# A change to a kernel

A Trainium2 kernel in Tile. Each change is traced through the code before it is run; then its result is given, and at the end why.

## The inputs

From the reference program:

~~~python
D_MODEL = 1024
BATCH = 1
SEQ = 1024
DEPTH = 2
DEC_BATCH = 8
DEC_SEQ = 8
PAST_LEN = 8192
PAGE_SIZE = 128
N_EVEN = (DEPTH + 1) // 2
N_ODD = DEPTH // 2
CONV_A_DIM = 512
CONV_A_WIDTH = 31
LN_EPS = 1e-5
RET_HEADS = 4
RET_QK_DIM = 128
RET_V_DIM = 128
RET_QK = RET_HEADS * RET_QK_DIM
RET_DIM = RET_HEADS * RET_V_DIM
RET_CHUNK = 128
ROPE_BASE = 10000.0
GN_EPS = 1e-5
IN_AB_DIM = 2 * CONV_A_DIM + 2 * RET_QK + 2 * RET_DIM
SPLIT_AB = (CONV_A_DIM, 2 * CONV_A_DIM, 2 * CONV_A_DIM + RET_QK, 2 * CONV_A_DIM + 2 * RET_QK, 2 * CONV_A_DIM + 2 * RET_QK + RET_DIM)
MIX_AB_DIM = CONV_A_DIM + RET_DIM
LRU_DIM = 1024
LRU_BLOCKS = 8
LRU_BLOCK = LRU_DIM // LRU_BLOCKS
LRU_CONV_WIDTH = 4
LRU_C = 8.0
FFN_DIM = 2816
FFN_CONV_WIDTH = 3
RMS_EPS = 1e-6
kernel_name = "hybrid_conformerconv_retention_rglru_convffn_step"
~~~

The reference program's inputs, by name, type and shape:

~~~text
x_prompt: float32 [1, 1024, 1024]
x_sample: float32 [8, 8, 1024]
state_conv_a: float32 [1, 8, 30, 512]
state_ret: float32 [1, 8, 4, 128, 128]
state_lru_conv: float32 [1, 8, 3, 1024]
state_lru_h: float32 [1, 8, 1024]
state_ffn_conv: float32 [2, 8, 2, 5632]
norm_mix: float32 [2, 1024]
norm_ffn: float32 [2, 1024]
norm_final: float32 [1024]
w_in_ab: float32 [1, 1024, 3072]
conv_a_w: float32 [1, 31, 512]
conv_a_b: float32 [1, 512]
ln_a_g: float32 [1, 512]
ln_a_b: float32 [1, 512]
gn_ret_g: float32 [1, 512]
w_out_ab: float32 [1, 1024, 1024]
w_in_c: float32 [1, 1024, 2048]
conv_c_w: float32 [1, 4, 1024]
conv_c_b: float32 [1, 1024]
w_lru_a: float32 [1, 8, 128, 128]
b_lru_a: float32 [1, 1024]
w_lru_x: float32 [1, 8, 128, 128]
b_lru_x: float32 [1, 1024]
lru_lambda: float32 [1, 1024]
w_out_c: float32 [1, 1024, 1024]
w_ffn_up: float32 [2, 1024, 5632]
ffn_conv_w: float32 [2, 3, 5632]
ffn_conv_b: float32 [2, 5632]
w_ffn_down: float32 [2, 2816, 1024]
~~~

## The kernel

This version passes the check below. Parts that the changes do not touch are left out, as marked.

~~~python
from contextlib import ExitStack
import concourse.bass as bass
import concourse.tile as tile
from concourse import mybir
from concourse._compat import with_exitstack
F32 = mybir.dt.float32
F32R = mybir.dt.float32r
AF = mybir.ActivationFunctionType
ALU = mybir.AluOpType
AX = mybir.AxisListType
P = 128
KD = 8
NP = 1024
NS = 64
NT = NP + NS
TT = [(0, 384), (384, 384), (768, 320)]
NFF = 22
EPS_RMS = 1e-6
EPS_LN = 1e-5
PAR = {}
_off = 0
for _name, _cols in (
    ("nmix0", 8), ("nffn0", 8), ("nmix1", 8), ("nffn1", 8), ("nfin", 8),
    ("ca_w", 31 * 4), ("ca_b", 4), ("ln_g", 4), ("ln_b", 4), ("gn_g", 4),
    ("cc_w", 4 * 8), ("cc_b", 8), ("ba", 8), ("bx", 8), ("lam", 8),
    ("fw0", 3 * 44), ("fb0", 44), ("fw1", 3 * 44), ("fb1", 44),
):
    PAR[_name] = _off
    _off += _cols
NPAR = _off
RC_TRI, RC_SM, RC_QD, RC_COL = 0, 128, 192, 192 + 512
NRC = RC_COL + 16
def weight_order():
# ... lines 34 to 36 left out
    for h in range(4):
        o += [("ab", 12 + h), ("ab", 16 + h), ("ab", 8 + h)]
        if h < 2:
            o += [("ab", 2 + h), ("ab", 6 + h)]
        else:
            o += [("ab", 20 + 2 * (h - 2)), ("ab", 21 + 2 * (h - 2))]
    o += [("oabB", 2), ("oabB", 3), ("oabA", 2), ("oabA", 3)] + [("oab", m) for m in range(4)]
    o += ffn_order(0)
    o += [("c", 8), ("c", 9), ("c", 0)]
    for i in range(1, 8):
        if i + 1 < 8:
            o.append(("c", 8 + i + 1))
        o.append(("c", i))
    o += [("oc", m) for m in range(8)]
    o += ffn_order(1)
    return o
def ffn_order(l):
    o = []
    for p in range(NFF):
        o += [("up%d" % l, p), ("up%d" % l, NFF + p)]
        if p % 2 == 0 and 2 <= p <= NFF - 4:
            o += [("dn%d" % l, p - 2), ("dn%d" % l, p - 1)]
    o += [("dn%d" % l, q) for q in range(NFF - 4, NFF)]
    return o
ORDER = weight_order()
@with_exitstack
def hybrid_step(ctx: ExitStack, tc: tile.TileContext, I, O):
    nc = tc.nc
    gammas = [1.0 - 2.0 ** (-5.0 - h) for h in range(4)]
    const = ctx.enter_context(tc.tile_pool(name="const", bufs=1))
    big = ctx.enter_context(tc.tile_pool(name="big", bufs=1))
    wpool = ctx.enter_context(tc.tile_pool(name="wpool", bufs=5))
    rawp = ctx.enter_context(tc.tile_pool(name="rawp", bufs=2))
    tmpp = ctx.enter_context(tc.tile_pool(name="tmpp", bufs=5))
    small = ctx.enter_context(tc.tile_pool(name="small", bufs=2))
    mmp = ctx.enter_context(tc.tile_pool(name="mmp", bufs=6, space=bass.MemoryType.PSUM))
    axp = ctx.enter_context(tc.tile_pool(name="axp", bufs=2, space=bass.MemoryType.PSUM))
    dramp = ctx.enter_context(tc.tile_pool(name="dramp", bufs=1, space=bass.MemoryType.DRAM))
    par = const.tile([P, NPAR], F32, name="par")
    ident = const.tile([P, P], F32, name="ident")
    epst = const.tile([P, 3], F32, name="epst")
    X = big.tile([P, KD, NT], F32, name="X")
    HH = big.tile([P, KD, NT], F32R, name="HH")
    HL = big.tile([P, KD, NT], F32R, name="HL")
    def pc(name, j):
        c = PAR[name] + j
        return par[:, c:c + 1]
    state = {"loaded": 0, "next": 0}
    wtiles = {}
    def load_to(n):
        while state["loaded"] < min(n, len(ORDER)):
            i = state["loaded"]
            raw = rawp.tile([P, 1024], F32, tag="raw", name="raw")
            nc.sync.dma_start(raw, I["w"][i])
            ws = wpool.tile([P, 2, KD, P], F32R, tag="ws", name="ws")
            whi = ws[:, 0].rearrange("p k f -> p (k f)")
            nc.scalar.activation(whi, raw, AF.Copy)
            nc.vector.tensor_tensor(ws[:, 1].rearrange("p k f -> p (k f)"), raw, whi.bitcast(F32), ALU.subtract)
            wtiles[i] = ws
            state["loaded"] += 1
    def get_w(key, ahead=4):
        i = state["next"]
        assert ORDER[i] == key, (ORDER[i], key)
        state["next"] += 1
        load_to(i + 1 + ahead)
        return wtiles.pop(i)
    def mm_tile(w, t):
        t0, n = TT[t]
        ps = mmp.tile([P, 512], F32, tag="mm", name="mm")
        last = KD - 1
        for k in range(KD):
            nc.tensor.matmul(ps[:, :n], w[:, 0, k], HH[:, k, t0:t0 + n], start=(k == 0), stop=False)
            nc.tensor.matmul(ps[:, :n], w[:, 0, k], HL[:, k, t0:t0 + n], start=False, stop=False)
            nc.tensor.matmul(ps[:, :n], w[:, 1, k], HH[:, k, t0:t0 + n], start=False, stop=(k == last))
        return ps
    def mm_group(ws, t):
        t0, n = TT[t]
        pss = [mmp.tile([P, 512], F32, tag="mm", name="mm") for _ in ws]
        for k in range(KD):
            for w, ps in zip(ws, pss):
                nc.tensor.matmul(ps[:, :n], w[:, 0, k], HH[:, k, t0:t0 + n], start=(k == 0), stop=False)
                nc.tensor.matmul(ps[:, :n], w[:, 1, k], HH[:, k, t0:t0 + n], start=False, stop=False)
                nc.tensor.matmul(ps[:, :n], w[:, 0, k], HL[:, k, t0:t0 + n], start=False, stop=(k == KD - 1))
        return pss
    def split(hi, lo, src):
        nc.scalar.activation(hi, src, AF.Copy)
        nc.vector.tensor_tensor(lo, src, hi.bitcast(F32), ALU.subtract)
    def rstd_bcast(acc, n, scale, eps_col):
        offs = [c * P for c in range(n // P)]
        if n % P:
            offs.append(n - P)
        nch = len(offs)
        pss = axp.tile([P, 512], F32, tag="ax", name="ax")
        for c, o in enumerate(offs):
            nc.tensor.transpose(pss[:, c * P:(c + 1) * P], acc[:, o:o + P], ident)
        r = small.tile([P, 4], F32, tag="r", name="r")
        nc.vector.tensor_reduce(r[:, :nch], pss[:, :nch * P].rearrange("p (c f) -> p c f", f=P), AX.X, ALU.add)
        nc.scalar.activation(r[:, :nch], r[:, :nch], AF.Sqrt, bias=epst[:, eps_col:eps_col + 1], scale=scale)
        nc.vector.reciprocal(r[:, :nch], r[:, :nch])
        psb = axp.tile([P, 512], F32, tag="ax", name="ax")
        for c, o in enumerate(offs):
            skip = 0 if c == 0 else max(0, offs[c - 1] + P - o)
            if skip:
                nc.tensor.transpose(psb[:, o + skip:o + P], r[skip:P, c:c + 1].to_broadcast([P - skip, P]),
                                    ident[skip:P, skip:P])
            else:
                nc.tensor.transpose(psb[:, o:o + P], r[:, c:c + 1].to_broadcast([P, P]), ident)
        return psb
    def rmsnorm(t, g, final=False):
        t0, n = TT[t]
        if final:
            step = 2 if t == 2 else 4
        acc = tmpp.tile([P, 512], F32, tag="tmp", name="acc")
        for m in range(KD):
            if m == 0:
                nc.scalar.activation(acc[:, :n], X[:, m, t0:t0 + n], AF.Square)
            else:
                sq = tmpp.tile([P, 512], F32, tag="tmp", name="sq")
                nc.scalar.activation(sq[:, :n], X[:, m, t0:t0 + n], AF.Square)
                nc.vector.tensor_tensor(acc[:, :n], acc[:, :n], sq[:, :n], ALU.add)
        psb = rstd_bcast(acc, n, 1.0 / 1024, 0)
        for m in range(KD):
            if final:
                nc.vector.scalar_tensor_tensor(X[:, m, t0:t0 + n], X[:, m, t0:t0 + n], pc(g, m), psb[:, :n],
                                               ALU.mult, ALU.mult)
                if m % step == step - 1:
                    nc.sync.dma_start(O["y"][:, m + 1 - step:m + 1, t0:t0 + n], X[:, m + 1 - step:m + 1, t0:t0 + n])
                continue
            hn = tmpp.tile([P, 512], F32, tag="tmp", name="hn")
            nc.vector.scalar_tensor_tensor(hn[:, :n], X[:, m, t0:t0 + n], pc(g, m), psb[:, :n], ALU.mult, ALU.mult)
            split(HH[:, m, t0:t0 + n], HL[:, m, t0:t0 + n], hn[:, :n])
    spill = [dramp.tile([P, KD, TT[t][1]], F32, name="spill%d" % t) for t in range(3)]
    def spill_x(t):
        t0, n = TT[t]
        nc.sync.dma_start(spill[t], X[:, :, t0:t0 + n])
    def unspill_x(t, m0=0, nm=4):
        t0, n = TT[t]
        nc.sync.dma_start(X[:, m0:m0 + nm, t0:t0 + n], spill[t][:, m0:m0 + nm])
    def out_proj(key, norm_g):
        NE = 3
        ws = []
        for m in range(NE):
            w = get_w((key, m))
            for t in range(3):
                t0, n = TT[t]
                ps = mm_tile(w, t)
                nc.vector.tensor_tensor(X[:, m, t0:t0 + n], X[:, m, t0:t0 + n], ps[:, :n], ALU.add)
        for m in range(NE, KD):
            ws.append(get_w((key, m), ahead=KD - 1 - m))
        for t in range(3):
            t0, n = TT[t]
            for m in range(NE, KD):
                ps = mm_tile(ws[m - NE], t)
                nc.vector.tensor_tensor(X[:, m, t0:t0 + n], X[:, m, t0:t0 + n], ps[:, :n], ALU.add)
            rmsnorm(t, norm_g)
    def half_mm(w, half, q, t):
        t0, n = TT[t]
        wv = w.rearrange("p e (k c) f -> p e k c f", c=2)
        for c in range(2):
            m = 2 * q + c
            ps = mmp.tile([P, 512], F32, tag="mm", name="mm")
            for k in range(4):
                kk = 4 * half + k
                nc.tensor.matmul(ps[:, :n], wv[:, 0, k, c], HH[:, kk, t0:t0 + n], start=(k == 0), stop=False)
                nc.tensor.matmul(ps[:, :n], wv[:, 1, k, c], HH[:, kk, t0:t0 + n], start=False, stop=False)
                nc.tensor.matmul(ps[:, :n], wv[:, 0, k, c], HL[:, kk, t0:t0 + n], start=False, stop=(k == 3))
            nc.vector.tensor_tensor(X[:, m, t0:t0 + n], X[:, m, t0:t0 + n], ps[:, :n], ALU.add)
    def ffn(l, norm_next, final):
        up, dn = "up%d" % l, "dn%d" % l
        fw, fb = "fw%d" % l, "fb%d" % l
        NE = 1026 + 80
        NY = NE - 2
        with ExitStack() as es:
            fp = es.enter_context(tc.tile_pool(name="ffn%d" % l, bufs=3))
            fst = fp.tile([P, 44, 18], F32, tag="fst", name="fst", bufs=1)
            nc.sync.dma_start(fst[:, :, 2:18], I["st_ffn"][l])
            def pair(p):
                tiles = (p, NFF + p)
                Z = []
                wts = []
                for f in tiles:
                    z = fp.tile([P, NE], F32, tag="Z", name="Z", bufs=3)
# ... lines 219 to 236 left out
            def act(tiles, Z):
                Y = []
                for j, f in enumerate(tiles):
                    z = Z[j]
                    y = fp.tile([P, NY], F32, tag="Y", name="Y", bufs=2)
# ... lines 242 to 251 left out
                a = fp.tile([P, 2, NT], F32R, tag="A", name="A", bufs=4)
# ... lines 253 to 260 left out
            def down(p0, acts, last):
                nq = len(acts)
                wd = [get_w((dn, p0 + q), ahead=4) for q in range(nq)]
                order = [(t, m) for t in range(3) for m in range(KD)] if last else \
                        [(t, m) for m in range(KD) for t in range(3)]
                for t, m in order:
                    t0, n = TT[t]
                    ps = mmp.tile([P, 512], F32, tag="mm", name="mm")
                    for q in range(nq):
                        a, w = acts[q], wd[q]
                        nc.tensor.matmul(ps[:, :n], w[:, 0, m], a[:, 0, t0:t0 + n], start=(q == 0), stop=False)
                        nc.tensor.matmul(ps[:, :n], w[:, 0, m], a[:, 1, t0:t0 + n], start=False, stop=False)
                        nc.tensor.matmul(ps[:, :n], w[:, 1, m], a[:, 0, t0:t0 + n], start=False, stop=(q == nq - 1))
                    nc.vector.tensor_tensor(X[:, m, t0:t0 + n], X[:, m, t0:t0 + n], ps[:, :n], ALU.add)
                    if last and m == KD - 1:
                        rmsnorm(t, norm_next, final)
                        if not final:
                            spill_x(t)
            pend = []
            for p in range(NFF):
                tz = pair(p)
                if p % 2 == 0 and 2 <= p <= NFF - 4:
                    down(p - 2, pend, False)
                    pend = []
                pend.append(act(*tz))
            nc.sync.dma_start(O["ffn"][l], fst)
            down(NFF - 4, pend, True)
    def bass_pad(y, NY):
        b = y[:, 1026:1026 + 78]
        full = b[:, 0:70].rearrange("p (b s) -> p b s", s=10)
        ap = full[:, :, 0:8]
        new = [list(x) for x in ap.ap]
        new[1][1] = 8
        return bass.AP(tensor=ap.tensor, offset=ap.offset, ap=new)
    def even_mixer():
        with ExitStack() as es:
            ep = es.enter_context(tc.tile_pool(name="even", bufs=1))
            cs = ep.tile([P, 2, NT], F32, name="cs")
            nc.sync.dma_start(cs, I["cs"])
            rc = ep.tile([P, NRC], F32, name="rc")
            nc.sync.dma_start(rc, I["rc"])
            Qm = ep.tile([P, 8, 64], F32, name="Qm")
            nc.gpsimd.memset(Qm, 0.0)
            M = X
            def glu(i0, tmajor):
                tiles = (i0,) if not tmajor else (0, 1)
                U, US, W = {}, {}, {}
                for i in tiles:
                    U[i] = ep.tile([P, 30 + NP], F32, tag="U", name="U", bufs=2)
                    US[i] = ep.tile([P, 8, 38], F32, tag="US", name="US", bufs=2)
                    nc.gpsimd.memset(U[i][:, 0:30], 0.0)
                    nc.sync.dma_start(US[i][:, :, 0:30], I["st_conv_a"][:, i])
                    W[i] = (get_w(("ab", i), ahead=4 if i > 1 else 3 - 2 * i), get_w(("ab", 4 + i), ahead=4 if i != 0 else 2))
                for t in range(3):
                    for i in tiles:
                        t0, n = TT[t]
                        psl = mm_tile(W[i][0], t)
                        psg = mm_tile(W[i][1], t)
                        sig = tmpp.tile([P, 512], F32, tag="tmp", name="sig")
                        nc.scalar.activation(sig[:, :n], psg[:, :n], AF.Sigmoid)
                        if t < 2:
                            nc.vector.tensor_tensor(U[i][:, 30 + t0:30 + t0 + n], sig[:, :n], psl[:, :n], ALU.mult)
                        else:
                            nc.vector.tensor_tensor(U[i][:, 30 + t0:30 + NP], sig[:, :256], psl[:, :256], ALU.mult)
                            nc.vector.tensor_tensor(US[i][:, :, 30:38],
                                                    sig[:, 256:320].rearrange("p (b s) -> p b s", s=8),
                                                    psl[:, 256:320].rearrange("p (b s) -> p b s", s=8), ALU.mult)
                for i in tiles:
                    nc.sync.dma_start(O["p_conv_a"][:, i], U[i][:, NP:NP + 30])
                    nc.sync.dma_start(O["s_conv_a"][:, i], US[i][:, :, 8:38])
                    pr = tc.cur_priority
                    tc.cur_priority = pr + 600
                    cv = M[:, i, 0:NP]
                    cvs = M[:, i, NP:NT].rearrange("p (b s) -> p b s", s=8)
                    for j in range(31):
                        wj = pc("ca_w", j * 4 + i)
                        if j == 0:
                            nc.vector.tensor_scalar(cv, U[i][:, 0:NP], wj, pc("ca_b", i), ALU.mult, ALU.add)
                            nc.vector.tensor_scalar(cvs, US[i][:, :, 0:8], wj, pc("ca_b", i), ALU.mult, ALU.add)
                        else:
                            nc.vector.scalar_tensor_tensor(cv, U[i][:, j:j + NP], wj, cv, ALU.mult, ALU.add)
                            nc.vector.scalar_tensor_tensor(cvs, US[i][:, :, j:j + 8], wj, cvs, ALU.mult, ALU.add)
                    tc.cur_priority = pr
            def rope(ps, t, dst):
                t0, n = TT[t]
                sw = tmpp.tile([P, 512], F32, tag="tmp", name="sw")
                nc.scalar.activation(sw[0:64, :n], ps[64:128, :n], AF.Copy)
                nc.scalar.activation(sw[64:128, :n], ps[0:64, :n], AF.Copy)
                nc.vector.tensor_tensor(dst, ps[:, :n], cs[:, 0, t0:t0 + n], ALU.mult)
                nc.vector.tensor_tensor(sw[:, :n], sw[:, :n], cs[:, 1, t0:t0 + n], ALU.mult)
                nc.vector.tensor_tensor(dst, dst, sw[:, :n], ALU.add)
            def head_proj(h):
                K = ep.tile([P, NT], F32, tag="K", name="K", bufs=1)
                V = ep.tile([P, NT], F32, tag="V", name="V", bufs=1)
                Q = M[:, 4 + h]
                S0 = ep.tile([P, 8, P], F32, tag="S0", name="S0", bufs=1)
                nc.sync.dma_start(S0, I["st_ret"][h])
                w = get_w(("ab", 12 + h))
                for t in range(3):
                    t0, n = TT[t]
                    rope(mm_tile(w, t), t, K[:, t0:t0 + n])
                w = get_w(("ab", 16 + h))
                for t in range(3):
                    t0, n = TT[t]
                    nc.scalar.activation(V[:, t0:t0 + n], mm_tile(w, t)[:, :n], AF.Copy)
                w = get_w(("ab", 8 + h))
                for t in range(3):
                    t0, n = TT[t]
                    rope(mm_tile(w, t), t, Q[:, t0:t0 + n])
                qd = rc[:, RC_QD + h * P:RC_QD + (h + 1) * P]
                Qp = Q[:, 0:NP].rearrange("p (c i) -> p c i", i=P)
                nc.vector.tensor_tensor(Qp, Qp, qd[:, None, :].to_broadcast([P, 8, P]), ALU.mult)
                Qs = Q[:, NP:NT].rearrange("p (b s) -> p b s", s=8)
                nc.vector.tensor_tensor(Qs, Qs, qd[:, None, 0:8].to_broadcast([P, 8, 8]), ALU.mult)
                return Q, K, V, S0
            def aux():
                return axp.tile([P, 512], F32, tag="ax", name="ax")
            def retention(h, Q, K, V, S0):
                col = lambda j: rc[:, RC_COL + 4 * h + j:RC_COL + 4 * h + j + 1]
                vtm = ep.tile([P, 9, P], F32, tag="vtm", name="vtm")
                ktm = ep.tile([P, 9, P], F32, tag="ktm", name="ktm")
                scm = ep.tile([P, 9, P], F32, tag="scm", name="scm")
                S = ep.tile([P, 8, P], F32, tag="S", name="S")
                nm = small.tile([P, 9], F32, tag="nm", name="nm")
                ss = small.tile([P, 9], F32, tag="ss", name="ss")
                def center(po, c0, n, rows):
                    nmv = nm[:rows, c0:c0 + n]
                    nc.vector.tensor_reduce(nmv, po[:rows, :n * P].rearrange("p (c v) -> p c v", v=P), AX.X, ALU.add)
                    nc.vector.tensor_scalar(nmv, nmv, -1.0 / 128, None, ALU.mult)
                    for q in range(n):
                        c = c0 + q
                        nc.scalar.activation(scm[:rows, c], po[:rows, q * P:(q + 1) * P], AF.Identity,
                                             bias=nm[:rows, c:c + 1])
                        junk = tmpp.tile([P, 512], F32, tag="tmp", name="junk")
                        nc.scalar.activation(junk[:rows, :P], scm[:rows, c], AF.Square, accum_out=ss[:rows, c:c + 1])
# ... lines 396 to 455 left out
                vbd = ep.tile([64, 8, P], F32, tag="V", name="vbd", bufs=1)
# ... lines 457 to 466 left out
                rg = small.tile([P, 9], F32, tag="rg", name="rg")
# ... lines 468 to 480 left out
                nc.tensor.transpose(pt[:, 0:64], scm[:64, 8], ident[:64, :64])
                nc.scalar.activation(Q[:, NP:NT], pt[:, 0:64], AF.Copy, scale=pc("gn_g", h))
            def gate(h):
                w = get_w(("ab", 20 + h))
                for t in range(3):
                    t0, n = TT[t]
                    ps = mm_tile(w, t)
                    sg = ep.tile([P, 384], F32, tag="sg", name="sg", bufs=2)
                    nc.scalar.activation(sg[:, :n], ps[:, :n], AF.Silu)
                    nc.vector.tensor_tensor(M[:, 4 + h, t0:t0 + n], M[:, 4 + h, t0:t0 + n], sg[:, :n], ALU.mult)
            def layernorm(t):
                t0, n = TT[t]
                chunks = [(o, min(P, n - o)) for o in range(0, n, P)]
                nm = small.tile([P, 3], F32, tag="lnm", name="lnm")
                ss = small.tile([P, 3], F32, tag="lss", name="lss")
                xt = []
                for c, (o, w) in enumerate(chunks):
                    pt = aux()
                    for i in range(4):
                        nc.tensor.transpose(pt[:w, i * P:(i + 1) * P], M[:, i, t0 + o:t0 + o + w], ident)
                    x = tmpp.tile([P, 512], F32, tag="tmp", name="xt")
                    nc.scalar.activation(x[:w], pt[:w], AF.Copy, accum_out=nm[:w, c:c + 1])
                    nc.vector.tensor_scalar(nm[:w, c:c + 1], nm[:w, c:c + 1], -1.0 / 512, None, ALU.mult)
                    junk = tmpp.tile([P, 512], F32, tag="tmp", name="junk")
                    nc.scalar.activation(junk[:w], pt[:w], AF.Square, bias=nm[:w, c:c + 1], accum_out=ss[:w, c:c + 1])
                    xt.append(x)
                nf = n // P
                nc.scalar.activation(ss[:, :nf], ss[:, :nf], AF.Sqrt, bias=epst[:, 1:2], scale=1.0 / 512)
                if n % P:
                    nc.scalar.activation(ss[:64, nf:nf + 1], ss[:64, nf:nf + 1], AF.Sqrt, bias=epst[:64, 1:2],
                                         scale=1.0 / 512)
                for c, (o, w) in enumerate(chunks):
                    nc.vector.reciprocal(ss[:w, c:c + 1], ss[:w, c:c + 1])
                    nc.vector.tensor_scalar(xt[c][:w], xt[c][:w], nm[:w, c:c + 1], ss[:w, c:c + 1], ALU.add, ALU.mult)
                for i in range(4):
                    pt = aux()
                    for c, (o, w) in enumerate(chunks):
                        nc.tensor.transpose(pt[:, o:o + w], xt[c][:w, i * P:(i + 1) * P], ident[:w, :w])
                    nc.scalar.activation(M[:, i, t0:t0 + n], pt[:, :n], AF.Silu, bias=pc("ln_b", i), scale=pc("ln_g", i))
            bm = ep.tile([64, 8], F32, name="bm")
            nc.sync.dma_start(bm, I["bm"])
            glu(0, True)
            for h in range(4):
                qkv = head_proj(h)
                retention(h, *qkv)
                if h < 2:
                    glu(2 + h, False)
                else:
                    gate(2 * (h - 2))
                    gate(2 * (h - 2) + 1)
            def prep_b(t):
                t0, n = TT[t]
                for k in (4, 5, 6, 7):
                    split(HH[:, k, t0:t0 + n], HL[:, k, t0:t0 + n], M[:, k, t0:t0 + n])
            def prep_a(t):
                t0, n = TT[t]
                layernorm(t)
                for k in range(4):
                    split(HH[:, k, t0:t0 + n], HL[:, k, t0:t0 + n], M[:, k, t0:t0 + n])
            for t in range(3):
                prep_b(t)
                unspill_x(t, 4)
            for q in (2, 3):
                w = get_w(("oabB", q))
                for t in range(3):
                    half_mm(w, 1, q, t)
            for t in range(3):
                prep_a(t)
                unspill_x(t, 0)
        for q in (2, 3):
            w = get_w(("oabA", q))
            for t in range(3):
                half_mm(w, 0, q, t)
        ws = [get_w(("oab", m)) for m in range(4)]
        for t in range(3):
            t0, n = TT[t]
            for m in range(4):
                ps = mm_tile(ws[m], t)
                nc.vector.tensor_tensor(X[:, m, t0:t0 + n], X[:, m, t0:t0 + n], ps[:, :n], ALU.add)
            rmsnorm(t, "nffn0")
    def odd_mixer():
        with ExitStack() as es:
            op = es.enter_context(tc.tile_pool(name="odd", bufs=1))
            M = X
            lw = op.tile([P, 2, 2, KD, P], F32R, name="lw")
            for q in range(2):
                raw = rawp.tile([P, 1024], F32, tag="raw", name="raw")
                nc.sync.dma_start(raw, I["w_lru"][q])
                whi = lw[:, q, 0].rearrange("p k f -> p (k f)")
                nc.scalar.activation(whi, raw, AF.Copy)
                nc.vector.tensor_tensor(lw[:, q, 1].rearrange("p k f -> p (k f)"), raw, whi.bitcast(F32), ALU.subtract)
            sti = op.tile([P, KD, 32], F32, name="sti")
            nc.sync.dma_start(sti, I["st_lru"])
            sto = op.tile([P, KD, 36], F32, name="sto")
            c1 = op.tile([P, 8], F32, name="c1")
            tz = op.tile([P, 8], F32, name="tz")
            tu = op.tile([P, 8], F32, name="tu")
            tw = op.tile([P, 8], F32, name="tw")
            hb = op.tile([P, 16], F32, name="hb")
            lam = par[:, PAR["lam"]:PAR["lam"] + 8]
            v = nc.vector
            v.tensor_scalar(hb, par[:, PAR["ba"]:PAR["ba"] + 16], 0.5, None, ALU.mult)
            v.tensor_scalar(tu, lam, -1.0, None, ALU.mult)
            v.tensor_tensor(tw, tu, lam, ALU.min)
            nc.scalar.activation(tw, tw, AF.Exp)
            v.tensor_scalar(tz, tw, 2.0, None, ALU.add)
            v.reciprocal(tz, tz)
            v.tensor_tensor(tz, tz, tw, ALU.mult)
            v.tensor_tensor(tw, tz, tz, ALU.mult)
            v.tensor_scalar(c1, tw, 1.0 / 19, 1.0 / 17, ALU.mult, ALU.add)
            for q in (15, 13, 11, 9, 7, 5, 3, 1):
                v.tensor_tensor(c1, c1, tw, ALU.mult)
                v.tensor_scalar(c1, c1, 1.0 / q, None, ALU.add)
            v.tensor_tensor(c1, c1, tz, ALU.mult)
            v.tensor_scalar(tu, tu, 0.0, None, ALU.max)
            v.scalar_tensor_tensor(c1, c1, 2.0, tu, ALU.mult, ALU.add)
            v.tensor_scalar(c1, c1, -4.0, None, ALU.mult)
            NR = 3 + NP + 88
            NX = NR - 3
            def rec(i):
                R = op.tile([P, NR], F32, tag="R", name="R", bufs=2)
                Rs = R[:, 3 + NP:].rearrange("p (b s) -> p b s", s=11)
                nc.gpsimd.memset(R[:, 0:3], 0.0)
                nc.gpsimd.tensor_copy(Rs[:, :, 0:3], sti[:, i, 0:24].rearrange("p (b s) -> p b s", s=3))
                w = get_w(("c", 8 + i))
                for t in range(3):
                    t0, n = TT[t]
                    ps = mm_tile(w, t)
                    if t < 2:
                        nc.scalar.activation(R[:, 3 + t0:3 + t0 + n], ps[:, :n], AF.Copy)
                    else:
                        nc.scalar.activation(R[:, 3 + t0:3 + NP], ps[:, :256], AF.Copy)
                        nc.scalar.activation(Rs[:, :, 3:11], ps[:, 256:320].rearrange("p (b s) -> p b s", s=8), AF.Copy)
                nc.gpsimd.tensor_copy(sto[:, i, 0:3], R[:, NP:NP + 3])
                nc.gpsimd.tensor_copy(sto[:, i, 3:27].rearrange("p (b s) -> p b s", s=3), Rs[:, :, 8:11])
                xe = op.tile([P, NX], F32, tag="xe", name="xe", bufs=1)
                v.tensor_scalar(xe, R[:, 0:NX], pc("cc_w", i), pc("cc_b", i), ALU.mult, ALU.add)
                for j in range(1, 4):
                    v.scalar_tensor_tensor(xe, R[:, j:j + NX], pc("cc_w", 8 * j + i), xe, ALU.mult, ALU.add)
                xc = op.tile([P, 2, NT], F32R, tag="xc", name="xc", bufs=1)
                ts_ = sample_view(xe)
                nc.scalar.activation(xc[:, 0, :NP], xe[:, :NP], AF.Copy)
                nc.scalar.activation(xc[:, 0, NP:].rearrange("p (b s) -> p b s", s=8), ts_, AF.Copy)
                v.tensor_tensor(xc[:, 1, :NP], xe[:, :NP], xc[:, 0, :NP].bitcast(F32), ALU.subtract)
                v.tensor_tensor(xc[:, 1, NP:].rearrange("p (b s) -> p b s", s=8), ts_,
                                xc[:, 0, NP:].bitcast(F32).rearrange("p (b s) -> p b s", s=8), ALU.subtract)
                A = op.tile([P, NT], F32, tag="A", name="A", bufs=1)
                G = op.tile([P, NT], F32, tag="G", name="G", bufs=1)
                B = op.tile([P, NT], F32, tag="B", name="B", bufs=1)
                for t in range(3):
                    t0, n = TT[t]
                    for q, dst in ((0, A), (1, G)):
                        ps = axp.tile([P, 512], F32, tag="ax", name="ax")
                        nc.tensor.matmul(ps[:, :n], lw[:, q, 0, i], xc[:, 0, t0:t0 + n], start=True, stop=False)
                        nc.tensor.matmul(ps[:, :n], lw[:, q, 0, i], xc[:, 1, t0:t0 + n], start=False, stop=False)
                        nc.tensor.matmul(ps[:, :n], lw[:, q, 1, i], xc[:, 0, t0:t0 + n], start=False, stop=True)
                        nc.scalar.activation(dst[:, t0:t0 + n], ps[:, :n], AF.Tanh, bias=hb[:, 8 * q + i:8 * q + i + 1],
                                             scale=0.5)
                nc.scalar.activation(A, A, AF.Exp, bias=c1[:, i:i + 1], scale=c1[:, i:i + 1])
                nc.scalar.activation(B, A, AF.Square)
                v.tensor_scalar(B, B, 1.0, -0.25, ALU.min, ALU.mult)
                nc.scalar.activation(B, B, AF.Sqrt, bias=epst[:, 2:3])
                v.scalar_tensor_tensor(G[:, :NP], G[:, :NP], 1.0, xe[:, :NP], ALU.add, ALU.mult)
                Gs = G[:, NP:].rearrange("p (b s) -> p b s", s=8)
                v.scalar_tensor_tensor(Gs, Gs, 1.0, ts_, ALU.add, ALU.mult)
                v.tensor_tensor(G, G, B, ALU.mult)
                hs = M[:, i]
                v.tensor_tensor_scan(hs[:, :NP], A[:, :NP], G[:, :NP], 0.0, ALU.mult, ALU.add)
                for b in range(8):
                    s = slice(NP + 8 * b, NP + 8 * b + 8)
                    v.tensor_tensor_scan(hs[:, s], A[:, s], G[:, s], sti[:, i, 24 + b:25 + b], ALU.mult, ALU.add)
                nc.gpsimd.tensor_copy(sto[:, i, 27:28], hs[:, NP - 1:NP])
                nc.gpsimd.tensor_copy(sto[:, i, 28:36], hs[:, NP + 7:NT:8])
            def sample_view(xe):
                ap = xe[:, 3 + NP:3 + NP + 77].rearrange("p (b s) -> p b s", s=11)[:, :, 0:8]
                new = [list(x) for x in ap.ap]
                new[1][1] = 8
                return bass.AP(tensor=ap.tensor, offset=ap.offset, ap=new)
            def gate(i):
                w = get_w(("c", i))
                for t in range(3):
                    t0, n = TT[t]
                    ps = mm_tile(w, t)
                    sg = op.tile([P, 384], F32, tag="sg", name="sg", bufs=2)
                    nc.scalar.activation(sg[:, :n], ps[:, :n], AF.Gelu_apprx_tanh)
                    v.tensor_tensor(M[:, i, t0:t0 + n], M[:, i, t0:t0 + n], sg[:, :n], ALU.mult)
            rec(0)
            for i in range(8):
                if i + 1 < 8:
                    rec(i + 1)
                gate(i)
            nc.sync.dma_start(O["lru"], sto)
            for t in range(3):
                t0, n = TT[t]
                for k in range(KD):
                    split(HH[:, k, t0:t0 + n], HL[:, k, t0:t0 + n], M[:, k, t0:t0 + n])
                unspill_x(t, 0, KD)
        out_proj("oc", "nffn1")
    nc.sync.dma_start(par, I["par"])
    for t in range(3):
        t0, n = TT[t]
        nc.sync.dma_start(X[:, :, t0:t0 + n], I["x"][:, :, t0:t0 + n])
        if t == 0:
            nc.sync.dma_start(ident, I["ident"])
            load_to(2)
    nc.vector.memset(epst[:, 0:1], EPS_RMS)
    nc.vector.memset(epst[:, 1:2], EPS_LN)
    nc.vector.memset(epst[:, 2:3], 0.25)
    for t in range(3):
        rmsnorm(t, "nmix0")
        spill_x(t)
    even_mixer()
    ffn(0, "nmix1", False)
    odd_mixer()
    ffn(1, "nfin", True)
    assert state["next"] == len(ORDER)
_OUTS = {
    "y": (P, KD, NT),
    "p_conv_a": (P, 4, 30),
    "s_conv_a": (P, 4, 8, 30),
    "p_ret": (4, P, P),
    "s_ret": (4, P, 8, P),
    "lru": (P, KD, 36),
    "ffn": (2, P, 44, 18),
}
def _constants():
# ... lines 707 to 709 left out
    pos = np.concatenate([np.arange(NP), np.tile(8192 + np.arange(8), 8)]).astype(f32)
    ang = (inv[:, None] * pos[None, :]).astype(np.float64)
    cos, sin = np.cos(ang).astype(f32), np.sin(ang).astype(f32)
    cs = np.stack([np.concatenate([cos, cos]), np.concatenate([-sin, sin])], 1)
    rc = np.zeros((P, NRC), f32)
    i = np.arange(P)
    rc[:, RC_TRI:RC_TRI + P] = i[None, :] >= i[:, None]
    s = np.arange(64)
    rc[:64, RC_SM:RC_SM + 64] = (s[None, :] >= s[:, None]) & (s[None, :] // 8 == s[:, None] // 8)
    scale = 128.0 ** -0.5
    for h in range(4):
        g = 1.0 - 2.0 ** (-5.0 - h)
        rc[:, RC_QD + h * P:RC_QD + (h + 1) * P] = (g ** (i + 1.0))[None, :]
        c = RC_COL + 4 * h
        rc[:, c] = scale * g ** -(i + 1.0)
        rc[:, c + 1] = scale * g ** (127.0 - i)
        rc[:64, c + 2] = scale * g ** -(s % 8 + 1.0)
        rc[:64, c + 3] = scale * g ** (7.0 - s % 8)
    ident = np.eye(P, dtype=f32)
    bm = (s[:, None] // 8 == np.arange(8)[None, :]).astype(f32)
    return {"cs": cs, "rc": rc, "ident": ident, "bm": bm}
def _layout(a):
    import numpy as np
    def cols(v, n):
        return v.reshape(n, P).T
    def rows(w):
        return w.reshape(KD, P, -1)
    src = {
        "oab": a["w_out_ab"][0], "ab": a["w_in_ab"][0], "c": a["w_in_c"][0], "oc": a["w_out_c"][0],
        "up0": a["w_ffn_up"][0], "up1": a["w_ffn_up"][1], "dn0": a["w_ffn_down"][0], "dn1": a["w_ffn_down"][1],
    }
    w = np.empty((len(ORDER), P, 1024), np.float32)
    for i, (key, f) in enumerate(ORDER):
        if key.startswith("dn"):
            w[i] = src[key][f * P:(f + 1) * P]
# ... lines 745 to 771 left out
def build(shapes):
    import concourse.bacc as bacc
    nc = bacc.Bacc("TRN2", target_bir_lowering=False, num_devices=1, dynamic_dma_scratch_size=1024)
    I = {n: nc.dram_tensor("in_" + n, s, F32, kind="ExternalInput").ap() for n, s in shapes.items()}
    O = {n: nc.dram_tensor("out_" + n, s, F32, kind="ExternalOutput").ap() for n, s in _OUTS.items()}
    with tile.TileContext(nc) as tc:
        hybrid_step(tc, I, O)
    return nc
# ... lines 780 to 807 left out
~~~

## The check

Each version is built for the chip and then run in the instruction-level simulator with its race detector on. The run must end, and the outputs must be finite and agree with the reference within bounds. A version can fail by a data race, a semaphore race, a deadlock, NaN or inf, wrong values, a read of memory that it has not written, or a refusal by the build. The simulator fills memory that was never written with NaN and refuses most reads of bytes that still belong to an earlier tile. Tile gives a tile its slot at its first write; tiles of one tag take their slots in the order in which the code first writes them, while other ready work may be reordered; a deadlock over slots is found when the kernel is built.

## Change 1, to the kernel above

~~~diff
--- before.py
+++ after.py
@@ -17,6 +17,7 @@
 NFF = 22
 EPS_RMS = 1e-6
 EPS_LN = 1e-5
+NWARM = 20
 PAR = {}
 _off = 0
 for _name, _cols in (
@@ -121,16 +122,19 @@
     def split(hi, lo, src):
         nc.scalar.activation(hi, src, AF.Copy)
         nc.vector.tensor_tensor(lo, src, hi.bitcast(F32), ALU.subtract)
-    def rstd_bcast(acc, n, scale, eps_col):
+    def rstd_bcast(acc, n, scale, eps_col, ss=None):
         offs = [c * P for c in range(n // P)]
         if n % P:
             offs.append(n - P)
         nch = len(offs)
-        pss = axp.tile([P, 512], F32, tag="ax", name="ax")
-        for c, o in enumerate(offs):
-            nc.tensor.transpose(pss[:, c * P:(c + 1) * P], acc[:, o:o + P], ident)
         r = small.tile([P, 4], F32, tag="r", name="r")
-        nc.vector.tensor_reduce(r[:, :nch], pss[:, :nch * P].rearrange("p (c f) -> p c f", f=P), AX.X, ALU.add)
+        if ss is None:
+            pss = axp.tile([P, 512], F32, tag="ax", name="ax")
+            for c, o in enumerate(offs):
+                nc.tensor.transpose(pss[:, c * P:(c + 1) * P], acc[:, o:o + P], ident)
+            nc.vector.tensor_reduce(r[:, :nch], pss[:, :nch * P].rearrange("p (c f) -> p c f", f=P), AX.X, ALU.add)
+        else:
+            nc.vector.tensor_tensor(r[:, :nch], ss[:, :nch, 0], ss[:, :nch, 1], ALU.add)
         nc.scalar.activation(r[:, :nch], r[:, :nch], AF.Sqrt, bias=epst[:, eps_col:eps_col + 1], scale=scale)
         nc.vector.reciprocal(r[:, :nch], r[:, :nch])
         psb = axp.tile([P, 512], F32, tag="ax", name="ax")
@@ -142,19 +146,33 @@
             else:
                 nc.tensor.transpose(psb[:, o:o + P], r[:, c:c + 1].to_broadcast([P, P]), ident)
         return psb
-    def rmsnorm(t, g, final=False):
+    def sums_pe(t):
+        t0, n = TT[t]
+        offs = [c * P for c in range(n // P)]
+        if n % P:
+            offs.append(n - P)
+        ss = small.tile([P, 3, 2], F32, tag="sse", name="sse")
+        for half in range(2):
+            for c, o in enumerate(offs):
+                pt = axp.tile([P, 512], F32, tag="ax", name="ax")
+                for q in range(4):
+                    nc.tensor.transpose(pt[:, q * P:(q + 1) * P], X[:, 4 * half + q, t0 + o:t0 + o + P], ident)
+                junk = tmpp.tile([P, 512], F32, tag="tmp", name="junk")
+                nc.scalar.activation(junk, pt, AF.Square, accum_out=ss[:, c, half:half + 1])
+        return ss
+    def rmsnorm(t, g, final=False, pe=False):
         t0, n = TT[t]
         if final:
             step = 2 if t == 2 else 4
-        acc = tmpp.tile([P, 512], F32, tag="tmp", name="acc")
-        for m in range(KD):
+        acc = None if pe else tmpp.tile([P, 512], F32, tag="tmp", name="acc")
+        for m in range(0 if pe else KD):
             if m == 0:
                 nc.scalar.activation(acc[:, :n], X[:, m, t0:t0 + n], AF.Square)
             else:
                 sq = tmpp.tile([P, 512], F32, tag="tmp", name="sq")
                 nc.scalar.activation(sq[:, :n], X[:, m, t0:t0 + n], AF.Square)
                 nc.vector.tensor_tensor(acc[:, :n], acc[:, :n], sq[:, :n], ALU.add)
-        psb = rstd_bcast(acc, n, 1.0 / 1024, 0)
+        psb = rstd_bcast(acc, n, 1.0 / 1024, 0, sums_pe(t) if pe else None)
         for m in range(KD):
             if final:
                 nc.vector.scalar_tensor_tensor(X[:, m, t0:t0 + n], X[:, m, t0:t0 + n], pc(g, m), psb[:, :n],
@@ -314,8 +332,7 @@
                 for t in range(3):
                     for i in tiles:
                         t0, n = TT[t]
-                        psl = mm_tile(W[i][0], t)
-                        psg = mm_tile(W[i][1], t)
+                        psl, psg = mm_group(W[i], t)
                         sig = tmpp.tile([P, 512], F32, tag="tmp", name="sig")
                         nc.scalar.activation(sig[:, :n], psg[:, :n], AF.Sigmoid)
                         if t < 2:
@@ -534,19 +551,19 @@
                     split(HH[:, k, t0:t0 + n], HL[:, k, t0:t0 + n], M[:, k, t0:t0 + n])
             def prep_a(t):
                 t0, n = TT[t]
-                layernorm(t)
                 for k in range(4):
                     split(HH[:, k, t0:t0 + n], HL[:, k, t0:t0 + n], M[:, k, t0:t0 + n])
             for t in range(3):
                 prep_b(t)
                 unspill_x(t, 4)
+            for t in range(3):
+                layernorm(t)
+                prep_a(t)
+                unspill_x(t, 0)
             for q in (2, 3):
                 w = get_w(("oabB", q))
                 for t in range(3):
                     half_mm(w, 1, q, t)
-            for t in range(3):
-                prep_a(t)
-                unspill_x(t, 0)
         for q in (2, 3):
             w = get_w(("oabA", q))
             for t in range(3):
@@ -597,20 +614,30 @@
             v.tensor_scalar(c1, c1, -4.0, None, ALU.mult)
             NR = 3 + NP + 88
             NX = NR - 3
-            def rec(i):
-                R = op.tile([P, NR], F32, tag="R", name="R", bufs=2)
-                Rs = R[:, 3 + NP:].rearrange("p (b s) -> p b s", s=11)
-                nc.gpsimd.memset(R[:, 0:3], 0.0)
-                nc.gpsimd.tensor_copy(Rs[:, :, 0:3], sti[:, i, 0:24].rearrange("p (b s) -> p b s", s=3))
-                w = get_w(("c", 8 + i))
+            def rec_mm(tiles):
+                Rt, W = {}, {}
+                for i in tiles:
+                    R = op.tile([P, NR], F32, tag="R", name="R", bufs=2)
+                    Rs = R[:, 3 + NP:].rearrange("p (b s) -> p b s", s=11)
+                    nc.gpsimd.memset(R[:, 0:3], 0.0)
+                    nc.gpsimd.tensor_copy(Rs[:, :, 0:3], sti[:, i, 0:24].rearrange("p (b s) -> p b s", s=3))
+                    Rt[i] = R
+                    W[i] = get_w(("c", 8 + i))
                 for t in range(3):
                     t0, n = TT[t]
-                    ps = mm_tile(w, t)
-                    if t < 2:
-                        nc.scalar.activation(R[:, 3 + t0:3 + t0 + n], ps[:, :n], AF.Copy)
-                    else:
-                        nc.scalar.activation(R[:, 3 + t0:3 + NP], ps[:, :256], AF.Copy)
-                        nc.scalar.activation(Rs[:, :, 3:11], ps[:, 256:320].rearrange("p (b s) -> p b s", s=8), AF.Copy)
+                    pss = mm_group([W[i] for i in tiles], t)
+                    for i, ps in zip(tiles, pss):
+                        R = Rt[i]
+                        Rs = R[:, 3 + NP:].rearrange("p (b s) -> p b s", s=11)
+                        if t < 2:
+                            nc.scalar.activation(R[:, 3 + t0:3 + t0 + n], ps[:, :n], AF.Copy)
+                        else:
+                            nc.scalar.activation(R[:, 3 + t0:3 + NP], ps[:, :256], AF.Copy)
+                            nc.scalar.activation(Rs[:, :, 3:11], ps[:, 256:320].rearrange("p (b s) -> p b s", s=8),
+                                                 AF.Copy)
+                return [Rt[i] for i in tiles]
+            def rec_chain(i, R):
+                Rs = R[:, 3 + NP:].rearrange("p (b s) -> p b s", s=11)
                 nc.gpsimd.tensor_copy(sto[:, i, 0:3], R[:, NP:NP + 3])
                 nc.gpsimd.tensor_copy(sto[:, i, 3:27].rearrange("p (b s) -> p b s", s=3), Rs[:, :, 8:11])
                 xe = op.tile([P, NX], F32, tag="xe", name="xe", bufs=1)
@@ -664,10 +691,13 @@
                     sg = op.tile([P, 384], F32, tag="sg", name="sg", bufs=2)
                     nc.scalar.activation(sg[:, :n], ps[:, :n], AF.Gelu_apprx_tanh)
                     v.tensor_tensor(M[:, i, t0:t0 + n], M[:, i, t0:t0 + n], sg[:, :n], ALU.mult)
-            rec(0)
-            for i in range(8):
+            R0, R1 = rec_mm([0, 1])
+            rec_chain(0, R0)
+            rec_chain(1, R1)
+            gate(0)
+            for i in range(1, 8):
                 if i + 1 < 8:
-                    rec(i + 1)
+                    rec_chain(i + 1, *rec_mm([i + 1]))
                 gate(i)
             nc.sync.dma_start(O["lru"], sto)
             for t in range(3):
@@ -676,18 +706,29 @@
                     split(HH[:, k, t0:t0 + n], HL[:, k, t0:t0 + n], M[:, k, t0:t0 + n])
                 unspill_x(t, 0, KD)
         out_proj("oc", "nffn1")
+    warm = wpool.tile([P, 512], F32R, tag="ws", name="warm")
+    nc.vector.memset(warm.bitcast(F32), 0.0)
+    nc.vector.memset(epst, 0.25)
+    nc.scalar.activation(epst[:, 2:3], epst[:, 2:3], AF.Sqrt)
+    psw = axp.tile([P, 512], F32, tag="ax", name="ax")
+    for _ in range(NWARM):
+        nc.tensor.matmul(psw, warm[:, :P], warm, start=True, stop=True)
+    t0, n = TT[0]
+    for m in range(0, KD, 2):
+        nc.sync.dma_start(X[:, m:m + 2, t0:t0 + n], I["x"][:, m:m + 2, t0:t0 + n])
+    nc.sync.dma_start(ident, I["ident"])
     nc.sync.dma_start(par, I["par"])
-    for t in range(3):
-        t0, n = TT[t]
-        nc.sync.dma_start(X[:, :, t0:t0 + n], I["x"][:, :, t0:t0 + n])
-        if t == 0:
-            nc.sync.dma_start(ident, I["ident"])
-            load_to(2)
+    load_to(2)
+    t0, n = TT[1]
+    nc.sync.dma_start(X[:, :, t0:t0 + n], I["x"][:, :, t0:t0 + n])
+    load_to(4)
+    t0, n = TT[2]
+    nc.sync.dma_start(X[:, :, t0:t0 + n], I["x"][:, :, t0:t0 + n])
     nc.vector.memset(epst[:, 0:1], EPS_RMS)
     nc.vector.memset(epst[:, 1:2], EPS_LN)
     nc.vector.memset(epst[:, 2:3], 0.25)
     for t in range(3):
-        rmsnorm(t, "nmix0")
+        rmsnorm(t, "nmix0", pe=(t > 0))
         spill_x(t)
     even_mixer()
     ffn(0, "nmix1", False)
~~~

### Trace

1. Hunks in order.
- `NWARM = 20`: a constant.
- `rstd_bcast`: optional `ss`. The transpose and reduce path becomes conditional, and `r` is allocated earlier.
- `sums_pe`: new tag `sse` in `small` (2 slots), using `ax` PSUM and `tmp`.
- `rmsnorm`: gains `pe`.
- `glu`: two `mm_tile` calls become one `mm_group`.
- Even mixer: layernorm, `prep_a` and `unspill_x(t, 0)` move ahead of the `oabB` products.
- `rec` splits into `rec_mm` and `rec_chain`; tiles 0 and 1 are multiplied together.
- Prologue: `warm` on tag `ws`, an early `epst` write and Sqrt, `psw` on `ax`, DMA order changed, `load_to(2)` then `load_to(4)`; `rmsnorm` uses `pe` for t = 1, 2.

2. Do the `sums_pe` indices fit? For t=1, t0=384, n=384, offs = 0, 128, 256. For t=2, t0=768, n=320, offs = 0, 128, 192; the last read ends at 768+192+128 = 1088 = NT. Each `pt` gets four 128-column transposes, so 512 fp32, one whole bank, and the ACT Square reads all of it. X, `ident` and `pt` are all F32. In range and fully written.

3. Is the value right? After transposing, a partition is a token and the free axis holds features 4*half*128 onward. `accum_out=ss[:, c, half:half + 1]` sums 512 squares. Does it need clearing first? `layernorm` takes `accum_out=nm[:w, c:c + 1]` from a fresh tile with no memset, and uses it as a mean, so it is an overwriting result. All six columns (c = 0..2, half = 0..1) are written before `ss[:, :nch, 0]` plus `ss[:, :nch, 1]` with nch=3. The result is the sum over 1024 features, scaled by 1/1024, plus `epst` column 0. The broadcast for t=2, c=2 has skip = 128+128-192 = 64; row 64 of that chunk is token 256, written to `psb[:, 256:320]`, with matching `ident[64:128, 64:128]`. The mean square is the same quantity as before.

4. Could `ax` (2 slots) or `tmp` (5) lock up? Each `pt` dies with its Square, and `psb` of the previous t occupies one slot until its `hn` products, which need only `tmp` slots. `junk` has no reader. With `pe`, `acc` is None and `range(0)` skips its loop, so nothing reads None; `rstd_bcast` receives `ss`. `psw` dies after 20 matmuls. No cycle.

5. Do products in `glu` change? `psl, psg = mm_group(W[i], t)` iterates a two-entry tuple. It takes two tiles of tag `mm` out of six. The groups interleave: k=0 opens each with `start`, and k=7 ends each with `stop`. Would the second start clear the first's bits? The Trainium skill's PSUM page limits the clear to the output's own 2 KiB bank, and [P, 512] F32 is exactly a bank per tile, so the groups stay independent. All three products per k remain: hi·HH, lo·HH, hi·HL.

6. Moved layernorm: who writes and reads X? `prep_b` has split M[:, 4:8], and `unspill_x(t, 4)` restores X[:, 4:8]. `layernorm(t)` reads and writes M[:, 0:4] over columns t; `prep_a(t)` copies them into HH/HL[:, 0:4]; `unspill_x(t, 0)` then overwrites them. `half_mm(w, 1, q, t)` for q=2,3 reads HH kk = 4..7 and adds into X m = 4..7, disjoint from 0..3. The conv of `glu(3)`, delayed by priority 600, writes M[:, 3] earlier in code, so tracked dependencies hold layernorm. Gate matmuls read HH[:, 0:4] before `prep_a` rewrites it, likewise tracked. The weight sequence oabB 2, 3, oabA 2, 3 is unchanged, and layernorm's live tiles remain three `xt` and a `junk`.

7. Weight order in the odd mixer: `rec_mm([0, 1])` takes c8, c9; `gate(0)` takes c0; i=1 takes c10, c1; a middle trip i=4 takes c13, c4; i=7 takes c7. `weight_order` lists ("c", 8), ("c", 9), ("c", 0), then the pairs. The asserts hold.

8. Slots there: with index b for c8, `get_w` loads through b+4 (five slots), then c9 asks for b+5, which waits on c8's release. Needed by c8's last use are c8 and c9 only, both loaded. R has two slots: R0, R1 live; R2's memset waits for the readers of R0, all inside `rec_chain(0, R0)`, issued before it. `xe`, `xc`, A, G, B with one slot each are taken by chain 0 then chain 1. No chain 0 instruction needs R2. Closed.

9. Are R columns all written? R[:, 0:3] memset, 3..1026 by t=0,1 and the 256-column part, Rs columns 0:3 and 3:11 cover all 88 beyond. `rec_chain` rebuilds `Rs` and uses no `w`. `R0, R1 =` unpacks the two-entry list; `*rec_mm([i + 1])` supplies one.

10. Prologue weights: `warm` takes one of five `ws` slots (2048 B under the 8192 B size), loads 0..3 the other four. The first `glu` fetches ask for at most 4, then the fourth asks for 8: load 4 reuses the `warm` slot, 5..7 wait on releases of 0..2 whose matmuls need only weights 0..3. No hold-up. The start of `weight_order` is left out, but consumption there did not change.

11. Is `warm` legal and written? `memset(warm.bitcast(F32), 0.0)` covers all 512 columns; matmul reads `warm[:, :P]` and `warm`, K=128, N=512, into a full bank. Zero needs no rounding to F32R. Whether the builder insists on an F32R-typed producer is not something the Trainium skill says; the bytes themselves are valid.

12. `epst`: whole tile 0.25, Sqrt in place on column 2 gives 0.5, later memsets set columns 0, 1 and column 2 back to 0.25. Dependencies on the same columns order these writes in turn and before the later reads of each column.

13. Input loads: TT[0] arrives in pairs m = 0, 2, 4, 6, covering eight; TT[1], TT[2] whole; `ident` and `par` precede their readers in code. HWDGE completion is not FIFO, but Tile's tracked waits cover each reader.

14. Space: growth is 2 × 32 = 64 B. Printed sums, padded to 32: const 2400+512+32 = 2944; big 104448; wpool 40960; rawp 8192; tmpp 10240; small 576+64 = 640; total 167424. The FFN pool adds 3168+13344+8832+34816 = 60160, giving 227584. Against 229376 less the 1024 scratch = 228352, 768 B remain. The even pool's printed tiles give 58336, lower; its hidden lines and those of `pair` and `act` are not counted. Tight, yet 64 B fits in what is printed.

15. Weighing: no ordering, value or slot fault appears. The riskiest new access is the `warm` matmul on a tile written through a F32 view; `nc.vector.memset(warm.bitcast(F32), 0.0)` closes its bytes, leaving only a builder type rule or the narrow space margin. The forecast is a pass, with build refusal the main alternative.

Verdict before the run: it passes the check (chance of passing: 81 in 100).

### Result

The version passed the check.

## Why change 1 passed

A near version was refused by the build:

~~~text
ValueError: Not enough space for pool "even" with 56.96875 kb per partition, max_allocated=0 in MemoryType.SB. There was 56.90625 kb per partition left
  Pool allocated at kernel.py:298
  line 808, in kernel: nc = build({n: v.shape for n, v in arrays.items()})
  line 800, in build: hybrid_step(tc, I, O)
~~~

From that version to this one (the hunks that bear on the fault; 5 others are left out):

~~~diff
--- before.py
+++ after.py
@@ -144,10 +147,24 @@
                 nc.tensor.transpose(psb[:, o:o + P], r[:, c:c + 1].to_broadcast([P, P]), ident)
         return psb
-    def rmsnorm(t, g, final=False):
+    def sums_pe(t):
+        t0, n = TT[t]
+        offs = [c * P for c in range(n // P)]
+        if n % P:
+            offs.append(n - P)
+        ss = small.tile([P, 3, 2], F32, tag="sse", name="sse")
+        for half in range(2):
+            for c, o in enumerate(offs):
+                pt = axp.tile([P, 512], F32, tag="ax", name="ax")
+                for q in range(4):
+                    nc.tensor.transpose(pt[:, q * P:(q + 1) * P], X[:, 4 * half + q, t0 + o:t0 + o + P], ident)
+                junk = tmpp.tile([P, 512], F32, tag="tmp", name="junk")
+                nc.scalar.activation(junk, pt, AF.Square, accum_out=ss[:, c, half:half + 1])
+        return ss
+    def rmsnorm(t, g, final=False, pe=False):
         t0, n = TT[t]
         if final:
             step = 2 if t == 2 else 4
-        acc = tmpp.tile([P, 512], F32, tag="tmp", name="acc")
-        for m in range(KD):
+        acc = None if pe else tmpp.tile([P, 512], F32, tag="tmp", name="acc")
+        for m in range(0 if pe else KD):
             if m == 0:
                 nc.scalar.activation(acc[:, :n], X[:, m, t0:t0 + n], AF.Square)
@@ -690,9 +707,11 @@
                 unspill_x(t, 0, KD)
         out_proj("oc", "nffn1")
-    warm = const.tile([P, 640], F32R, name="warm")
+    warm = wpool.tile([P, 512], F32R, tag="ws", name="warm")
     nc.vector.memset(warm.bitcast(F32), 0.0)
+    nc.vector.memset(epst, 0.25)
+    nc.scalar.activation(epst[:, 2:3], epst[:, 2:3], AF.Sqrt)
     psw = axp.tile([P, 512], F32, tag="ax", name="ax")
     for _ in range(NWARM):
-        nc.tensor.matmul(psw, warm[:, 512:640], warm[:, :512], start=True, stop=True)
+        nc.tensor.matmul(psw, warm[:, :P], warm, start=True, stop=True)
     t0, n = TT[0]
     for m in range(0, KD, 2):
~~~

SBUF space is where it could most easily have broken. The line that keeps it is `warm = wpool.tile([P, 512], F32R, tag="ws", name="warm")`. Its 2048 B sit inside an existing 8192 B `ws` slot, so `const` does not grow.

The near version had `const.tile([P, 640], F32R, name="warm")`, which is 2560 B of its own. The message says `even` needs 56.96875 kb = 58336 B and 58272 B were left, so it was 64 B short. The printed `even` tiles add up to exactly 58336 B.

This version drops the 2560 B and adds 64 B for `sse` (two 32 B slots). That leaves 58272 + 2560 - 64 = 60768 B, 2432 B more than `even` needs. The FFN pool's printed tiles take 60160 B, which leaves 608 B there.

The deciding rule, that a pool must fit in what is left per partition, comes from the message. Borrowing the slot is safe. `warm` and loads 0 to 3 fill the five slots, and load 4 has to wait only for the 20 warm-up matmuls. `nc.vector.memset(warm.bitcast(F32), 0.0)` writes every column that they read.

On a chip. No chip run of this version is shown, and a pass in the simulator leaves that open.

The trace in hindsight. Step 14 decided it. Its 167424 B base, 58336 B for `even` and 60160 B for the FFN pool all recount correctly.

One figure there is false: "228352, 768 B remain". The message implies 169920 + 58272 = 228192 B in all, so 608 B remain. The message alone does not explain the missing 160 B.

Step 14 left hidden `even` lines uncounted. The message's 58336 B shows that they add nothing. Hidden lines of `pair` and `act` stay unlisted, but the build shows that their pool fits.

Step 11's doubt about an F32R producer is settled for the builder only. Step 10 rightly gave `warm` one `ws` slot, though it did not name this as the saving over a separate allocation.

To carry over. When a change adds a scratch tile to a kernel with nearly full SBUF, add up every later pool in padded bytes. Check whether the tile takes new space or borrows a slot whose tag is already larger.
